# A change to a kernel

A Trainium2 kernel in raw Bass. Each change is traced through the code before it is run; then its result is given, and at the end why.

## The inputs

From the reference program:

~~~python
D_MODEL = 1024
BATCH = 1
SEQ = 512
DEPTH = 2
HEAD_DIM = 64
ROPE_THETA = 10000.0
Q_BLOCK = 128
A_HEADS = 8
A_KV_HEADS = 2
A_WINDOW = 128
B_HEADS = 4
IDX_HEADS = 4
IDX_DIM = 64
IDX_TOPK_MAX = 256
IDX_W_SCALE = (IDX_HEADS * IDX_DIM) ** -0.5
C_HEADS = 4
C_NOPE = 64
C_ROPE = 32
C_V = 64
C_Q_RANK = 256
C_KV_RANK = 128
A_Q = A_HEADS * HEAD_DIM
A_KV = A_KV_HEADS * HEAD_DIM
B_Q = B_HEADS * HEAD_DIM
B_KV = HEAD_DIM
IDX_Q = IDX_HEADS * IDX_DIM
IN_SPLITS = (A_Q, A_KV, A_KV, B_Q, B_KV, B_KV, IDX_Q, IDX_DIM, IDX_HEADS, C_Q_RANK, C_KV_RANK, C_ROPE)
IN_COLS = A_Q + 2 * A_KV + B_Q + 2 * B_KV + IDX_Q + IDX_DIM + IDX_HEADS + C_Q_RANK + C_KV_RANK + C_ROPE
MIX_WIDTH = A_HEADS * HEAD_DIM + B_HEADS * HEAD_DIM + C_HEADS * C_V
N_EXPERTS = 16
N_GROUPS = 4
EXPERTS_PER_GROUP = N_EXPERTS // N_GROUPS
TOP_K = 2
D_EXPERT = 256
DEEPNORM_ALPHA = (2 * DEPTH) ** 0.25
DEEPNORM_BETA = (8 * DEPTH) ** -0.25
LN_EPS = 1e-5
RMS_EPS = 1e-6
N_A_LAYERS = DEPTH // 2
def setup_inputs(seed=0):
    out = dict(first_inputs(seed))
    for name, value in second_inputs(seed + 1).items():
        if name != "x":
            out[name + "_2"] = value
    return out
def setup_inputs(seed=0):
    import zlib
    import numpy as np
    out = dict(_drawn_inputs(seed))
    spreads = {}
    factors = {'attn_sinks': 6.903, 'c_q_norm_g': 8.0, 'c_kv_norm_g': 8.0}
    for name, (base, spread) in spreads.items():
        noise = np.random.default_rng([zlib.crc32(name.encode()), seed]).standard_normal(out[name].shape)
        drawn = base * np.exp(spread * noise) if base else spread * noise
        out[name] = __import__('jax').numpy.asarray(drawn.astype(out[name].dtype))
    for name, factor in factors.items():
        out[name] = (out[name] * factor).astype(out[name].dtype)
    return out
~~~

## The kernel

This version passes the check below. Parts that the changes do not touch are left out, as marked.

~~~python
from contextlib import ExitStack
import numpy as np
import concourse.bass as bass
from concourse import mybir
F32, F32R, I32 = mybir.dt.float32, mybir.dt.float32r, mybir.dt.int32
ALU = mybir.AluOpType
ACT = mybir.ActivationFunctionType
AX = mybir.AxisListType
P, T, D, L = 128, 512, 1024, 2
KD = D // P
NT = T // P
HD = 64
ALPHA = float((2 * L) ** 0.25)
LN_EPS, RMS_EPS = 1e-5, 1e-6
TOPK = 128
E, TOKG = 16, 4
RING = 2
SLOT = 12 * P + 32
GK = 11
MASKED = -1.0e30
CAUSAL = -1.0e38
TAKEN = -3.0e38
J_ROPE, N_ROPE, J_UP, J_OUT, N_JOBS = 6, 11, 17, 18, 18 + 8 + 96
A_ROPE, A_UP, A_OUT, A_ROUTER, A_MOE, N_ACC = 6, 17, 25, 33, 34, 130
J_MOE = J_OUT + 8
UNITS = 64
UNITS_D = 64 * 1
W_FULL, W_KR, W_VA, W_VB, W_UP, W_DOWN = KD * P, KD * 64, KD * P, KD * 68, 12 * P, GK * P
TWO_PI = (6.28125, 0.0019350051879882812, 3.019916050561733e-07)
PI_BELOW = 3.1415925
def build_program(nc, a, out):
    gates_dram = nc.dram_tensor("gates_scratch", (E, T), F32, kind="Internal").ap()
    keys_dram = [nc.dram_tensor(f"keys_scratch_{n}", (P, KD * T), F32R, kind="Internal").ap() for n in ("hi", "lo")]
    with ExitStack() as ctx:
        cursor = [(nc.sbuf_base + 63) // 64 * 64]
        def sb(name, shape, dt=F32):
            size = int(np.prod(shape[1:])) * 4
            t = nc.alloc_sbuf_tensor_at(name, shape, dt, offset=cursor[0])
            cursor[0] += (size + 31) // 32 * 32
            assert cursor[0] <= nc.sbuf_usable_end, name
            return t
        def flat(t):
            return t[:, :, :].rearrange("p k t -> p (k t)")
        def one(ap, i):
            return ap[bass.ds(i, 1)].rearrange("a p n -> (a p) n")
        x = sb("x", [P, KD, T])
        xs_hi, xs_lo = sb("xs_hi", [P, KD, T], F32R), sb("xs_lo", [P, KD, T], F32R)
        stage = sb("w_stage", [P, RING, SLOT])
        w_hi, w_lo = sb("w_hi", [P, RING, SLOT], F32R), sb("w_lo", [P, RING, SLOT], F32R)
        sum1, sum2, sq = sb("sum1", [P, T]), sb("sum2", [P, T]), sb("squares", [P, 2, T])
# ... lines 51 to 53 left out
        pick = sb("pick", [P, 64])
# ... lines 55 to 70 left out
        va, vb, vc = sb("v_a", [P, NT, P]), sb("v_b", [P, NT, 68]), sb("v_c", [P, NT, 256])
        maskb = sb("mask_b", [P, NT, T])
        rl = sb("index_relu", [P, 2, T])
        prob, probt = sb("prob", [P, 4, T]), sb("prob_t", [P, 2, T])
# ... lines 75 to 88 left out
        dcol = sb("d_cols", [P, 2])
        dq, dv = sb("d_heads", [P, 6, T]), sb("d_v", [P, NT, 384])
        mask_d = sb("mask_d", [P, NT, T + 2 * P])
        dprob, dprobt = sb("d_prob", [P, 2, 768]), sb("d_prob_t", [P, 768])
        dm_hi, dm_lo = sb("d_mix_hi", [P, 4, T], F32R), sb("d_mix_lo", [P, 4, T], F32R)
# ... lines 94 to 97 left out
        ps = ctx.enter_context(nc.psum_tensor("ps", [P, 8, T], F32))
        STAT, RB, MB = 2, 3, 4
        sem = lambda name: ctx.enter_context(nc.semaphore(name))
# ... lines 101 to 107 left out
        consts_made = sem("consts_made")
        tile_ready, xs_hi_done, xs_ready = sem("tile_ready"), sem("xs_hi_done"), sem("xs_ready")
        sq_ready, sq_used = sem("squares_ready"), sem("squares_used")
        x_new, x_landed = sem("x_new"), sem("x_landed")
        stat_in, stat_full, rstd_ready, rb_full = sem("stat_in"), sem("stat_full"), sem("rstd_ready"), sem("rb_full")
# ... lines 113 to 134 left out
        JL, AL = N_JOBS // 2, N_ACC // 2
        SECOND = ["ffn0", "pool", "ffn1", "ffn2", "dilated", "ffn3"]
        PAIRS = {"f": 30, "p": 12, "d": 24}
        JS = {n: L * JL + sum(PAIRS[m[0]] for m in SECOND[:i]) for i, n in enumerate(SECOND)}
        AS = {n: L * AL + JS[n] - L * JL for n in SECOND}
        FILL = {"ffn0": 5, "pool": 6, "pool_out": 7, "ffn1": 8, "ffn2": 9, "dilated": 10, "ffn3": 11}
        NORM = {n: 6 + i for i, n in enumerate(
            ["ffn0", "ffn0_out", "pool", "pool_out", "ffn1", "ffn1_out", "ffn2", "ffn2_out",
             "dilated", "dilated_out", "ffn3", "ffn3_out"])}
        SQ = {n: 8 * (i - 6) + 32 for n, i in NORM.items()}
        X_NEW = {"ffn0": None, "pool": 0, "ffn1": 8, "ffn2": 16, "dilated": 24, "ffn3": 32}
        GAIN = {"ffn0": 0, "ffn0_out": 1, "pool": 2, "pool_out": 3, "ffn1": 4, "ffn1_out": 5, "ffn2": 6,
                "ffn2_out": 7, "dilated": 8, "dilated_out": 9, "ffn3": 10, "ffn3_out": 11, "keys": 12}
        COPIES = 12
        def units():
            for t in range(4):
                for h in range(2):
                    for qt in range(NT):
                        r, k0 = slice(64 * h, 64 * h + 64), max(qt - 1, 0)
                        yield dict(q=heads[r, t, qt * P:qt * P + P], keys=[(heads[r, 4, k0 * P:qt * P + P], 0)],
                                   W=(qt - k0 + 1) * P, mask=mask_a[:, (0 if qt else P):2 * P], scale=0.125,
                                   sink=4 * h + t, v=[va[:, b, 64 * h:64 * h + 64] for b in range(k0, qt + 1)],
                                   row=64 * h, tile=t, at=qt * P)
            for h in range(4):
                for qt in range(NT):
                    yield dict(q=qc[0:96, h, qt * P:qt * P + P], keys=[(kc[0:96, h, 0:qt * P + P], 0)],
                               W=(qt + 1) * P, mask=mask_c[:, (3 - qt) * P:T], scale=96 ** -0.5, sink=None,
                               v=[vc[:, b, 64 * h:64 * h + 64] for b in range(qt + 1)],
                               row=64 * (h % 2), tile=6 + h // 2, at=qt * P)
            for h in range(4):
                for qt in range(NT):
                    r = slice(64 * (h % 2), 64 * (h % 2) + 64)
                    yield dict(q=heads[r, 5 + h // 2, qt * P:qt * P + P], keys=[(heads[r, 7, 0:qt * P + P], 0)],
                               W=(qt + 1) * P, mask=maskb[:, qt, 0:(qt + 1) * P], scale=0.125, sink=None,
                               v=[vb[:, b, 0:64] for b in range(qt + 1)],
                               row=64 * (h % 2), tile=4 + h // 2, at=qt * P)
        def units_d():
            for h in range(2):
                r = slice(64 * h, 64 * h + 64)
                for c in range(4):
                    cols = slice(c * P, c * P + P)
                    yield dict(q=[dq[r, g, cols] for g in range(3)],
                               keys=[(dq[r, 3, :], 0), (dq[r, 4, cols], T), (dq[r, 5, cols], T + P)],
                               W=T + 2 * P, mask=c, scale=0.125, sink=None,
                               v=[dv[:, b, 64 * h:64 * h + 64] for b in range(4)]
                                 + [dv[:, c, g * P + 64 * h:g * P + 64 * h + 64] for g in (1, 2)],
                               row=64 * h, at=c * P)
        def by_class(t, ordered=False):
            return t.rearrange("p (c i) -> p c i", c=4) if ordered else t.rearrange("p (i c) -> p c i", c=4)
        def norm_tile(m):
            return (tmp, rot)[m // 2 % 2][:, m % 2, :]
        UN, UD = list(units()), list(units_d())
        IX = [(qt, h) for qt in range(1, NT) for h in range(4)]
        DEEP = dict(ring=4, scores=3, exps=2, mix=1, o_hi=2, o_lo=3, banks=(2, 3, 0, 1))
        WIDE = dict(ring=2, scores=2, exps=1, mix=0, o_hi=1, o_lo=1, banks=(2, 4))
        waited = sem("waited")
        def hold(eng, sem_, value):
            eng.wait_ge(sem_, value)
            eng.sem_inc(waited, 1)
        block = ctx.enter_context(nc.Block())
        @block.sync
        def _(sp):
            def load(jp, s, n, src):
                sp.wait_ge(w_split, 2 * jp + s + 1)
                sp.dma_start(stage[:, s, 0:n], src).then_inc(w_landed[s], 16)
# ... lines 200 to 234 left out
            for name in SECOND:
                j = JS[name]
                if name[0] == "f":
                    n = int(name[3])
                    for g in range(2):
                        first = 1 if n + g == 0 else 0
                        with sp.Fori(first, GK) as i:
                            for s in range(2):
                                load(j + 15 * g + i, s, W_FULL, one(a["f_gu"], n * 44 + g * 22 + s + 2 * i))
# ... lines 244 to 258 left out
                        load(j, s, W_FULL, a["d_qk"][s])
                    def pair(p):
                        with sp.Fori(1, 3) as i:
                            for s in range(2):
                                load(j + p * 5 + i, s, W_FULL, one(a["d_qk"], p * 6 + 2 * i + s))
                        with sp.Fori(0, 2) as i:
                            for s in range(2):
                                load(j + p * 5 + 3 + i, s, KD * 96, one(a["d_v"], p * 4 + 2 * i + s))
                    with sp.Fori(0, 3) as p:
                        pair(p)
                        for s in range(2):
                            load(j + p * 5 + 5, s, W_FULL, one(a["d_qk"], p * 6 + 6 + s))
                    pair(3)
                    with sp.Fori(0, 4) as i:
                        for s in range(2):
                            load(j + 20 + i, s, 4 * P, one(a["d_out"], 2 * i + s))
            for m in range(0, KD, 2):
                sp.wait_ge(y_final, m + 2)
                sp.dma_start(out[:, m * T:(m + 2) * T], x[:, m:m + 2, :].rearrange("p k t -> p (k t)")).then_inc(out_stored, 16)
            sp.wait_ge(out_stored, 64)
        @block.gpsimd
        def _(pool):
            nc.gpsimd.memset(ones[:, :], 1.0).then_inc(consts_made, 1)
            nc.gpsimd.memset(pick[:, :], 0.0)
            pool.drain()
            for i in range(8):
                nc.gpsimd.memset(pick[:, 9 * i:9 * i + 1], 1.0).then_inc(consts_made, 1)
            with pool.Fori(0, L) as l:
                hold(pool, kr_ready, l + 1)
                for h in range(4):
                    nc.gpsimd.tensor_copy(kc[64:96, h, :], krope[64:96, :]).then_inc(kr_copied, 1)
                hold(pool, gt_copied, l + 1)
                pool.dma_start(gates_dram, gates_t[:, :]).then_inc(gates_stored, 16)
                hold(pool, gates_stored, l * 16 + 16)
                with pool.Fori(0, E) as e:
                    hold(pool, gb_used, l * E + e + 1)
                    pool.dma_start(gb[:, :].rearrange("p (a t) -> p a t", a=1), gates_dram[bass.ds(e, 1), :].partition_broadcast(P)).then_inc(gb_landed, 16)
            hold(pool, place_free, L + 1)
            pool.dma_start(dcol[:, :], a["dcol"]).then_inc(pos_landed, 16)
            pool.dma_start(sum1[:, :].bitcast(I32).rearrange("p (a t) -> p a t", a=1), a["pos"].partition_broadcast(P)).then_inc(pos_landed, 16)
            hold(pool, hk_split, KD)
            for t, d in ((hs_hi, keys_dram[0]), (hs_lo, keys_dram[1])):
                pool.dma_start(d, t[:, GK - KD:GK, :].rearrange("p k t -> p (k t)")).then_inc(hk_stored, 16)
            hold(pool, hk_stored, 32)
            hold(pool, acc_full, 2 * (AS["ffn2"] + 30))
            for t, d in ((ks_hi, keys_dram[0]), (ks_lo, keys_dram[1])):
                pool.dma_start(flat(t), d).then_inc(hk_landed, 16)
            hold(pool, place_free, L + 3)
            pool.dma_start(flat(mask_d), a["mask_d"]).then_inc(mask_landed, 16)
        @block.tensor
        def _(pe):
            def three(o, lh, ll, rh, rl_, start, stop):
                pe.matmul(o, lh, rh, start=start, stop=False)
                pe.matmul(o, lh, rl_, start=False, stop=False)
                return pe.matmul(o, ll, rh, start=False, stop=stop)
            def begin(jp, s, ap, b):
                pe.wait_ge(w_split, 2 * jp + s + 1 + RING)
                pe.wait_ge(acc_free[b], ap + 1)
            def job(jp, s, ap, b, hi, lo, K=KD, M=P, waits=None, before=None):
                begin(jp, s, ap, b)
                for k in range(K):
                    if before is not None:
                        before(k)
                    if waits is not None:
                        pe.wait_ge(waits[0], waits[1] + k + 1)
                    last = three(ps[0:M, b, :], w_hi[:, s, k * M:k * M + M], w_lo[:, s, k * M:k * M + M],
                                 hi[:, k, :], lo[:, k, :], k == 0, k == K - 1)
                last.then_inc(acc_full, 1)
            def turn(n, b, N, bank):
                pe.wait_ge(v_evacuated, n + 1)
                for t in range(NT):
                    last = pe.transpose(ps[:, bank, t * N:t * N + N], rot[0:N, b, t * P:t * P + P], ident[0:N, 0:N])
                last.then_inc(v_turned, 1)
            def stats(n, tables):
                pe.wait_ge(stat_in, n + 1)
                for i, t in enumerate(tables):
                    for q in range(NT):
                        last = pe.matmul(ps[:, STAT, 4 * i + q:4 * i + q + 1], t[:, q * P:q * P + P], ones[:, 0:1],
                                         start=True, stop=True)
                last.then_inc(stat_full, 1)
            def add_stats(n0, m, values=None):
                pe.wait_ge(sq_ready, n0 + m + 1)
                for q in range(NT):
                    at = slice(q * P, q * P + P)
                    if values is not None:
                        pe.matmul(ps[:, STAT, 0:8], values[:, m, at], pick[:, 8 * q + 32:8 * q + 40],
                                  start=m == 0 and q == 0, stop=False)
                    last = pe.matmul(ps[:, STAT, 0:8], sq[:, m % 2, at], pick[:, 8 * q:8 * q + 8],
                                     start=m == 0 and q == 0 and values is None, stop=m == KD - 1 and q == NT - 1)
                last.then_inc(sq_used, 1)
            def with_stats(n0, tile_job, values=None):
                for m in range(KD + 2):
                    if m < KD:
                        tile_job(m)
                    if m >= 2:
                        add_stats(n0, m - 2, values)
            def spread(n, banks):
                pe.wait_ge(rstd_ready, n + 1)
                for i, b in enumerate(banks):
                    for q in range(NT):
                        last = pe.matmul(ps[:, b, q * P:q * P + P],
                                         small[:, 4 * i + q:4 * i + q + 1].to_broadcast([P, P]), ident[:, :],
                                         start=True, stop=True)
                last.then_inc(rb_full, 1)
            def scores(un, n, F):
                b = F["banks"][n % len(F["banks"])]
                q = un["q"] if isinstance(un["q"], list) else [un["q"]]
                for i, (k, at) in enumerate(un["keys"]):
                    w = k.shape[-1]
                    last = pe.matmul(ps[:, b + at // T, at % T:at % T + w], q[i], k, start=True, stop=True)
                last.then_inc(s_full, 1)
            def transposes(un, n, c0, probs, bank, ring):
                pe.wait_ge(p_norm, c0 + n + 1)
                for i in range(un["W"] // P):
                    last = pe.transpose(ps[:, bank + i // 4, (i % 4) * P:(i % 4) * P + P], probs[:, n % ring, i * P:i * P + P],
                                        ident[:, :])
                last.then_inc(pt_full, 1)
            def mix(un, n, c0, probs_t, o):
                pe.wait_ge(pt_copied, c0 + n + 1)
                if n >= 2:
                    pe.wait_ge(o_split, c0 + n - 1)
                nb = un["W"] // P
                for i in range(nb):
                    last = pe.matmul(o, un["v"][i], probs_t[:, i * P:i * P + P], start=(i == 0), stop=(i == nb - 1))
                last.then_inc(o_full, 1)
            def attend(U, c0, F, probs, t_bank, probs_t, o_of):
                N = len(U)
                for n in range(F["scores"]):
                    scores(U[n], n, F)
                for n in range(N + F["mix"]):
                    ahead = n + F["scores"]
                    if ahead < N and F is DEEP:
                        if ahead >= 4:
                            pe.wait_ge(masked, c0 + ahead - 3)
                        scores(U[ahead], ahead, F)
                    if n < N:
                        transposes(U[n], n, c0, probs, t_bank(n), F["ring"])
                    if ahead < N and F is WIDE:
                        scores(U[ahead], ahead, F)
                    m = n - F["mix"]
# ... lines 399 to 402 left out
            with pe.Fori(0, L) as l:
                j, c = l * JL, l * AL
                for i in range(4):
                    job(j + i // 2, i % 2, c + i // 2, i % 2, xs_hi, xs_lo, M=64 if i == 3 else P,
                        waits=(xs_ready, l * 16) if i == 0 else None)
                job(j + 2, 0, c + 2, 0, xs_hi, xs_lo)
                job(j + 2, 1, c + 2, 1, xs_hi, xs_lo, M=68)
                turn(2 * l, 0, P, 5)
                turn(2 * l + 1, 1, 68, 6)
                stats(l, [sum2, sum1])
                with pe.Fori(0, 5) as i:
                    for s in range(2):
                        job(j + 3 + i, s, c + 3 + i, s, xs_hi, xs_lo)
                spread(3 * l, [RB, MB])
                job(j + 8, 0, c + 8, 0, xs_hi, xs_lo)
                pe.wait_ge(w_split, 2 * (j + 8) + 2 + RING)
                for i in range(4):
# ... lines 420 to 441 left out
                for n, (qt, h) in enumerate(IX):
                    if n >= 2:
                        pe.wait_ge(ix_relu, l * len(IX) + n - 1)
                    r = slice(64 * (h % 2), 64 * (h % 2) + 64)
                    pe.matmul(ps[:, 2 + n % 2, 0:(qt + 1) * P], heads[r, 8 + h // 2, qt * P:qt * P + P],
                              heads[r, 10, 0:(qt + 1) * P], start=True, stop=True).then_inc(ix_full, 1)
# ... lines 448 to 452 left out
                attend(UN, u0_, DEEP, prob, lambda n: 4 + n % 2, lambda n: probt[:, n % 2, :],
                       lambda un, n: ps[un["row"]:un["row"] + 64, 6 + n % 2, 0:P])
                hold(pe, o_split, u0_ + UNITS)
                with_stats(l * 16, lambda m: job(j + 9 + m // 2, m % 2, c + 12 + (m + 1) // 2, 1 - m % 2, xs_hi, xs_lo), x)
                spread(3 * l + 1, [RB, MB])
                pe.wait_ge(wr_ready, 1)
                pe.wait_ge(acc_free[1], c + 17)
                for k in range(KD):
                    pe.wait_ge(xs_ready, l * 16 + 8 + k + 1)
                    last = three(ps[0:E, 1, :], wr_hi[:, k * E:k * E + E], wr_lo[:, k * E:k * E + E],
                                 xs_hi[:, k, :], xs_lo[:, k, :], k == 0, k == KD - 1)
                last.then_inc(acc_full, 1)
                hold(pe, logits_copied, l + 1)
                for t in range(NT):
                    last = pe.transpose(ps[:, STAT, t * E:t * E + E], gates_t[:, t * P:t * P + P], ident[0:E, 0:E])
                last.then_inc(logits_full, 1)
                jm, cm = j + J_MOE // 2, c + A_MOE // 2
                def gate_up(q, i):
                    for s in range(2):
                        job(jm + q * 12 + i, s, cm + q * 12 + i, s, xs_hi, xs_lo)
                gate_up(0, 0)
                pe.wait_ge(gates_ready, l + 1)
                for t in range(NT):
                    last = pe.transpose(ps[0:E, STAT, t * P:t * P + P], rt[:, 0, t * E:t * E + E], ident[:, :])
                last.then_inc(gt_full, 1)
                with pe.Fori(0, 3) as q:
                    with pe.Fori(1, 8) as i:
                        gate_up(q, i)
                    with pe.Fori(0, 4) as i:
                        for s in range(2):
                            job(jm + q * 12 + 8 + i, s, cm + q * 12 + 8 + i, s, hs_hi, hs_lo,
                                waits=(h_ready, l * 32 + q * 8) if s == 0 else None)
                    gate_up(q + 1, 0)
                with pe.Fori(1, 8) as i:
                    gate_up(3, i)
                with_stats(l * 16 + 8, lambda m: job(jm + 44 + m // 2, m % 2, cm + 44 + m // 2, m % 2, hs_hi, hs_lo,
                                                     waits=(h_ready, l * 32 + 24) if m == 0 else None), y)
                spread(3 * l + 2, [RB, MB])
            def first_jobs(name, j, c):
                job(j, 0, c, 0, xs_hi, xs_lo, waits=(xs_ready, FILL[name] * 8), before=lambda k: add_stats(SQ[name], k))
                job(j, 1, c, 1, xs_hi, xs_lo, before=lambda k: spread(NORM[name], [RB]) if k == 4 else None)
            def dense(name):
                j, c, n = JS[name], AS[name], int(name[3])
                first_jobs(name, j, c)
                for g in range(2):
                    with pe.Fori(1 - g, GK) as i:
                        for s in range(2):
                            job(j + 15 * g + i, s, c + 15 * g + i, s, xs_hi, xs_lo)
                    h_tiles = (h_ready, 64 + n * 22 + g * GK)
                    if g == 0:
                        with pe.Fori(0, 4) as i:
                            for s in range(2):
                                job(j + 11 + i, s, c + 11 + i, s, hs_hi, hs_lo, K=GK, waits=h_tiles if s == 0 else None)
                with_stats(SQ[name + "_out"],
                           lambda m: job(j + 26 + m // 2, m % 2, c + 26 + m // 2, m % 2, hs_hi, hs_lo, K=GK,
                                         waits=h_tiles if m == 0 else None))
                spread(NORM[name + "_out"], [RB])
            def pooling():
                j, c = JS["pool"], AS["pool"]
                first_jobs("pool", j, c)
                with pe.Fori(1, 4) as i:
                    for s in range(2):
                        job(j + i, s, c + i, s, xs_hi, xs_lo)
                for g in range(4):
                    pe.wait_ge(k_ready, 2 * g + 2)
                    for s in range(2):
                        job(j + 4 + g, s, c + 4 + g, s, po_hi[:, 2 * g:2 * g + 2, :], po_lo[:, 2 * g:2 * g + 2, :], K=2)
                with_stats(SQ["pool_out"], lambda m: job(j + 8 + m // 2, m % 2, c + 8 + m // 2, m % 2, xs_hi, xs_lo,
                                                         waits=(xs_ready, FILL["pool_out"] * 8) if m == 0 else None))
                spread(NORM["pool_out"], [RB])
            def dilated():
                j, c = JS["dilated"], AS["dilated"]
                def pair(p, first):
                    jp, cp = j + p * 5, c + p * 5
                    pe.wait_ge(o_split, L * UNITS + p * 8)
                    for i in range(6):
                        if first and i < 2:
                            if i == 0:
                                first_jobs("dilated", j, c)
                            continue
                        hi, lo = (xs_hi, xs_lo) if i < 3 else (ks_hi, ks_lo)
                        if i == 3:
                            pe.wait_ge(hk_landed, 32)
                        job(jp + i // 2, i % 2, cp + i // 2, i % 2, hi, lo)
                    for i in range(4):
                        job(jp + 3 + i // 2, i % 2, cp + 3 + i // 2, i % 2, ks_hi, ks_lo, M=96)
                        if i >= 1:
                            if i == 3:
# ... lines 541 to 550 left out
                with pe.Fori(1, 4) as p:
                    pair(p, False)
                pe.wait_ge(o_split, L * UNITS + 32)
                with_stats(SQ["dilated_out"],
                           lambda m: job(j + 20 + m // 2, m % 2, c + 20 + m // 2, m % 2, dm_hi, dm_lo, K=4))
                spread(NORM["dilated_out"], [RB])
            dense("ffn0")
            pooling()
            dense("ffn1")
            dense("ffn2")
            dilated()
            dense("ffn3")
        @block.scalar
        def _(act):
            copy = lambda o, i: nc.scalar.activation(o, i, ACT.Copy)
            def split(jp, s, n, free_at=None):
                act.wait_ge(w_landed[s], 16 * jp + 16)
                if free_at is not None:
                    act.wait_ge(acc_full, free_at)
                copy(w_hi[:, s, 0:n], stage[:, s, 0:n]).then_inc(w_hi_done, 1)
            def square(n, s, t):
                act.wait_ge(sq_used, n + 1)
                nc.scalar.activation(sq[:, s:s + 1, :], t, ACT.Square).then_inc(sq_ready, 1)
            def take_x(name):
                for m in range(KD):
                    if X_NEW[name] is not None:
                        act.wait_ge(x_new, X_NEW[name] + m + 1)
                    t, hi = x[:, m, :], xs_hi[:, m, :]
                    if name == "dilated":
                        t, hi = by_class(t), by_class(hi, True)
                    nc.scalar.activation(hi, t, ACT.Identity, scale=ngain[:, GAIN[name], m:m + 1]).then_inc(xs_hi_done, 1)
                    square(SQ[name] + m, m % 2, x[:, m:m + 1, :])
            def layer_norm(f, g):
                for m in range(KD):
                    act.wait_ge(tile_ready, 8 * f + m + 1)
                    for o in (x[:, m, :], xs_hi[:, m, :]):
                        last = nc.scalar.activation(o, norm_tile(m), ACT.Identity, bias=lng[:, g + 1, m:m + 1],
                                                    scale=lng[:, g, m:m + 1])
                    last.then_inc(xs_hi_done, 1)
            def rotate(c2, b, full):
                act.wait_ge(acc_full, c2 + 1)
                for h in range(4):
                    last = copy(rot[32 * h:32 * h + 32, b, :], ps[32 * (h ^ 1):32 * (h ^ 1) + 32, b, :])
                last.then_inc(rot_ready, 1)
            def exps(un, n, c0, probs, ring):
                b = n % ring
                act.wait_ge(masked, c0 + n + 1)
                if un["sink"] is not None:
                    nc.scalar.activation(col[:, b, 2:3], nsink[:, un["sink"]:un["sink"] + 1], ACT.Exp,
                                         bias=col[:, b, 0:1], scale=-1.0)
                nc.scalar.activation(probs[:, b, 0:un["W"]], probs[:, b, 0:un["W"]], ACT.Exp, bias=col[:, b, 0:1],
                                     scale=-1.0, accum_out=col[:, b, 1:2]).then_inc(p_exp, 1)
            def attend(U, c0, F, probs, probs_t, t_bank, o_of, hi_of):
                N = len(U)
                for n in range(F["exps"]):
                    exps(U[n], n, c0, probs, F["ring"])
                for n in range(N + F["o_hi"]):
                    if n + F["exps"] < N:
                        exps(U[n + F["exps"]], n + F["exps"], c0, probs, F["ring"])
                    if n < N:
                        W = U[n]["W"]
# ... lines 612 to 621 left out
            def silu_pair(jp, ap, n, s0, s1, scaled=None):
                split(jp + 1, 0, s0, 2 * ap + 1)
                if scaled is not None:
                    act.wait_ge(gate_scaled, scaled + 1)
                    nc.scalar.activation(sg[:, :], tmp[:, 0, :], ACT.Silu).then_inc(sg_ready, 1)
                else:
                    act.wait_ge(sg_used, n + 1)
                    nc.scalar.activation(sg[:, :], ps[:, 0, :], ACT.Silu).then_inc(sg_ready, 1)
                    act.drain().then_inc(acc_free[0], 1)
                split(jp + 1, 1, s1, 2 * ap + 2)
            def down_squares(n0, j1, c1, n_w, n_next, Y=y):
                with act.Fori(0, 3) as i:
                    for s in range(2):
                        split(j1 + i, s, n_w, 2 * (c1 + i) + s + 1)
                        act.wait_ge(acc_free[s], c1 + 2 + i)
                        square(n0 + 2 * i + s, s, Y[:, bass.ds(2 * i + s, 1), :])
                if n_next is not None:
                    split(j1 + 3, 0, n_next, 2 * (c1 + 3) + 1)
                for s in range(2):
                    act.wait_ge(acc_free[s], c1 + 5)
                    square(n0 + 6 + s, s, Y[:, 6 + s:7 + s, :])
                if n_next is not None:
                    split(j1 + 3, 1, n_next, 2 * (c1 + 3) + 2)
            act.wait_ge(x_landed, 16)
            for m in range(KD):
                copy(xs_hi[:, m, :], x[:, m, :]).then_inc(xs_hi_done, 1)
            split(0, 0, W_FULL)
            split(0, 1, W_FULL)
            act.wait_ge(const_landed, 144)
            copy(wr_hi[:, :], wr[:, :]).then_inc(wr_hi_done, 1)
            with act.Fori(0, L) as l:
# ... lines 653 to 666 left out
                for s, N, o in ((0, P, va), (1, 68, vb)):
                    act.wait_ge(v_turned, 2 * l + s + 1)
                    copy(flat(o), ps[:, 5 + s, 0:NT * N]).then_inc(act_copied, 1)
                with act.Fori(0, 4) as i:
                    for s in range(2):
# ... lines 672 to 700 left out
                attend(UN, l * UNITS, DEEP, prob, lambda n: probt[:, n % 2, :], lambda n: 4 + n % 2,
                       lambda un, n: ps[un["row"]:un["row"] + 64, 6 + n % 2, 0:P],
                       lambda un: xs_hi[un["row"]:un["row"] + 64, un["tile"], un["at"]:un["at"] + P])
                for m in range(KD):
                    split(j + 10 + m // 2, m % 2, W_FULL, 2 * (c + 12) + m + 2)
# ... lines 706 to 711 left out
                act.wait_ge(logits_full, l + 1)
                nc.scalar.activation(rt[:, 1, :], ps[:, STAT, 0:NT * E], ACT.Tanh, scale=0.5).then_inc(r_tanh, 1)
                act.wait_ge(gt_full, l + 1)
                copy(gates_t[:, :], ps[0:E, STAT, :]).then_inc(gt_copied, 1)
                act.preload_act_table(ACT.Silu)
                jm, cm = j + J_MOE // 2, c + A_MOE // 2
                def gate_up(q):
                    with act.Fori(0, 8) as i:
                        silu_pair(jm + q * 12 + i, cm + q * 12 + i, l * 32 + q * 8 + i, W_FULL, W_FULL)
# ... lines 721 to 727 left out
                layer_norm(2 * l + 2, 2)
            def dense(name, last=False):
                j, c, n = JS[name], AS[name], int(name[3])
                take_x(name)
                if name == "ffn0":
                    for i in range(2):
                        act.wait_ge(tab_in, i + 1)
                        nc.scalar.activation(dtab[:, i, :], dtab[:, i, :], ACT.Sin).then_inc(tab_done, 1)
                if name == "ffn2":
                    for m in range(KD):
                        act.wait_ge(hk_ready, m + 1)
                        copy(by_class(hs_hi[:, GK - KD + m, :], True), by_class(y[:, m, :])).then_inc(hk_hi_done, 1)
                act.preload_act_table(ACT.Silu)
                for g in range(2):
                    jg, c_g, n_g = j + 15 * g, c + 15 * g, 64 + 22 * n + GK * g
                    with act.Fori(0, GK - 1) as i:
                        silu_pair(jg + i, c_g + i, n_g + i, W_FULL, W_FULL, n_g - 64 + i)
                    silu_pair(jg + 10, c_g + 10, n_g + 10, W_DOWN, W_DOWN, n_g - 64 + 10)
                    if g == 0:
                        with act.Fori(0, 3) as i:
                            for s in range(2):
                                split(jg + 12 + i, s, W_DOWN, 2 * (c_g + 11 + i) + s + 1)
                        for s in range(2):
                            split(jg + 15, s, W_FULL, 2 * (c_g + 14) + s + 1)
                down_squares(SQ[name + "_out"], j + 27, c + 26, W_DOWN, None if last else W_FULL)
            dense("ffn0")
            j, c = JS["pool"], AS["pool"]
            take_x("pool")
# ... lines 756 to 760 left out
            for m in range(8):
                n_w = 2 * P if m < 6 else W_FULL
                split(j + 5 + m // 2, m % 2, n_w, 2 * c + 8 + m + 1)
                act.wait_ge(tile_ready, 8 * (1 + 2 * L) + m + 1)
                copy(xs_hi[:, m, :], tmp[:, m % 2, :]).then_inc(xs_hi_done, 1)
            down_squares(SQ["pool_out"], j + 9, c + 8, W_FULL, W_FULL)
            dense("ffn1")
            dense("ffn2")
            j, c = JS["dilated"], AS["dilated"]
            take_x("dilated")
            act.preload_act_table(ACT.Exp)
            with act.Fori(0, 4) as p:
# ... lines 773 to 786 left out
                attend(UD, L * UNITS + p * 8, WIDE, dprob, lambda n: dprobt[:, :], lambda n: 6,
                       lambda un, n: ps[un["row"]:un["row"] + 64, n % 2, 0:P],
                       lambda un: dm_hi[un["row"]:un["row"] + 64, bass.ds(p, 1), un["at"]:un["at"] + P])
            down_squares(SQ["dilated_out"], j + 21, c + 20, 4 * P, W_FULL, yd)
            dense("ffn3", last=True)
        @block.vector
        def _(v):
            V = nc.vector
            tt, ts, stt = V.tensor_tensor, V.tensor_scalar, V.scalar_tensor_tensor
            def split(jp, s, n):
                v.wait_ge(w_hi_done, 2 * jp + s + 1)
                tt(w_lo[:, s, 0:n], stage[:, s, 0:n], w_hi[:, s, 0:n].bitcast(F32), ALU.subtract).then_inc(w_split, 1)
            def norm_columns(n, kind, n0, half=False):
                if kind == "c":
                    v.drain().then_inc(stat_in, 1)
                    v.wait_ge(stat_full, n0 + 1)
                else:
                    v.wait_ge(sq_used, n0 + KD + 2)
                r, mean, var, t = small[:, 0:8], small[:, 8:12], small[:, 16:24], small[:, 24:32]
                w = 8 if kind == "c" else 4
# ... lines 807 to 836 left out
                v.drain().then_inc(rstd_ready, 1)
            def norm(n, kind, n0, half=False, meanwhile=None):
                norm_columns(n, kind, n0, half)
                if meanwhile is not None:
                    meanwhile()
                hold(v, rb_full, n + 1)
            def layer_norm(n, f, src, n0, meanwhile=None):
                norm(n, "ln", n0, meanwhile=meanwhile)
                for i in range(KD + 3):
                    if i < KD:
                        tt(norm_tile(i), src[:, i, :], ps[:, RB, :], ALU.mult)
                    if 1 <= i <= KD:
                        tt(norm_tile(i - 1), norm_tile(i - 1), ps[:, MB, :], ALU.add).then_inc(tile_ready, 1)
                    if i >= 3:
                        m = i - 3
                        v.wait_ge(xs_hi_done, 8 * f + m + 1)
                        tt(xs_lo[:, m, :], x[:, m, :], xs_hi[:, m, :].bitcast(F32), ALU.subtract).then_inc(xs_ready, 1)
                    v.drain()
            def rope(a2, r, b, dst, cos, sin):
                v.wait_ge(acc_full, a2 + 1)
                v.wait_ge(rot_ready, r + 1)
                tt(dst, ps[:, b:b + 1, :], cos, ALU.mult)
                tt(tmp[:, b:b + 1, :], rot[:, b:b + 1, :], sin, ALU.mult).then_inc(acc_free[b], 1)
                v.drain()
                tt(dst, dst, tmp[:, b:b + 1, :], ALU.add).then_inc(heads_ready, 1)
            def mask_scores(un, n, c0, F, probs):
                b, W, bank = n % F["ring"], un["W"], F["banks"][n % len(F["banks"])]
                if n >= F["ring"]:
                    v.wait_ge(pt_full, c0 + n - F["ring"] + 1)
                hold(v, s_full, c0 + n + 1)
                src = ps[:, bank, 0:W] if F is DEEP else ps[:, bank:bank + 2, :].rearrange("p b t -> p (b t)")[:, 0:W]
                m = un["mask"] if F is DEEP else mask_d[:, un["mask"], :]
                init = 3.0e38 if un["sink"] is None else nsink[:, un["sink"]:un["sink"] + 1]
                V.tensor_tensor_reduce(probs[:, b, 0:W], src, m, -un["scale"], init, ALU.add, ALU.min,
                                       col[:, b, 0:1]).then_inc(masked, 1)
            def attend(U, c0, F, probs, o_of, hi_of, lo_of, between=None):
                N = len(U)
                def low(m):
                    if 0 <= m < N:
                        v.wait_ge(o_hi_done, c0 + m + 1)
                        tt(lo_of(U[m]), o_of(U[m], m), hi_of(U[m]).bitcast(F32), ALU.subtract).then_inc(o_split, 1)
                for n in range(F["exps"]):
                    mask_scores(U[n], n, c0, F, probs)
                for n in range(N + F["o_lo"]):
# ... lines 881 to 894 left out
                    if n < N:
                        W = U[n]["W"]
# ... lines 897 to 900 left out
            def out_tile(ap, s, m, Y, add):
                v.wait_ge(acc_full, 2 * ap + s + 1)
                ym = Y[:, bass.ds(m, 1), :]
                if add:
                    tt(ym, ym, ps[:, s:s + 1, :], ALU.add).then_inc(acc_free[s], 1)
                else:
                    ts(ym, ps[:, s:s + 1, :], 1.0, None, ALU.mult).then_inc(acc_free[s], 1)
            def out_tiles(j1, c1, n_w, more, Y, add, tile=None):
                tile = tile or out_tile
                with v.Fori(0, 3) as i:
                    for s in range(2):
                        split(j1 + i, s, n_w)
                        tile(c1 + i, s, 2 * i + s, Y, add)
                if more:
                    split(j1 + 3, 0, W_FULL)
                for s in range(2):
                    tile(c1 + 3, s, 6 + s, Y, add)
            def router():
# ... lines 919 to 958 left out
                tt(rt[:, 0, :].rearrange("p (t e) -> p t e", e=E), rt[:, 6, :].rearrange("p (t e) -> p t e", e=E),
                   inv.unsqueeze(2).to_broadcast([P, NT, E]), ALU.mult).then_inc(gates_ready, 1)
            def scale_gate(ap):
                v.wait_ge(acc_full, 2 * ap + 1)
                tt(tmp[:, 0, :], ps[:, 0, :], rstd[:, :], ALU.mult).then_inc(acc_free[0], 1)
                v.drain().then_inc(gate_scaled, 1)
            def hidden(ap, n, k, gate=None, last_of_gate=False, scaled=False):
                v.drain()
                if scaled:
# ... lines 968 to 994 left out
            for m in range(KD):
                v.wait_ge(xs_hi_done, m + 1)
                tt(xs_lo[:, m, :], x[:, m, :], xs_hi[:, m, :].bitcast(F32), ALU.subtract).then_inc(xs_ready, 1)
            split(0, 0, W_FULL)
            split(0, 1, W_FULL)
# ... lines 1000 to 1002 left out
            with v.Fori(0, L) as l:
# ... lines 1004 to 1062 left out
                B_MASKED = 48 - DEEP["exps"]
# ... lines 1064 to 1091 left out
                def experts(q):
                    with v.Fori(0, 4) as e:
                        for f in range(2):
                            for s in range(2):
                                split(jm + q * 12 + 1 + 2 * e + f, s, W_FULL)
                            hidden(cm + q * 12 + 2 * e + f, l * 32 + q * 8 + 2 * e + f, 2 * e + f,
                                   gate=(l * 16 + q * 4 + e) * 16 + 16, last_of_gate=(f == 1))
# ... lines 1099 to 1108 left out
            def low_part(name, m):
                v.wait_ge(xs_hi_done, 8 * FILL[name] + m + 1)
                t, hi, lo = x[:, m, :], xs_hi[:, m, :].bitcast(F32), xs_lo[:, m, :]
                if name == "dilated":
                    t, hi, lo = by_class(t), by_class(hi, True), by_class(lo, True)
                stt(lo, t, ngain[:, GAIN[name], m:m + 1], hi, ALU.mult, ALU.subtract).then_inc(xs_ready, 1)
            def statistics(name):
                norm(NORM[name], "rms", SQ[name])
                V.tensor_copy(rstd[:, :], ps[:, RB, :])
                v.drain()
            def residual(name, t, half, meanwhile, after):
                norm(NORM[name], "rms", SQ[name], half, meanwhile)
                for m in range(KD + (3 if after else 1)):
                    if m < KD:
                        stt(tmp[:, m % 2, :], t[:, m, :], ngain[:, GAIN[name], m:m + 1], ps[:, RB, :], ALU.mult, ALU.mult)
                    if 1 <= m <= KD:
                        tt(x[:, m - 1, :], x[:, m - 1, :], tmp[:, (m - 1) % 2, :], ALU.add).then_inc(x_new if after else y_final, 1)
                    if after and m >= 3:
                        low_part(after, m - 3)
                    v.drain()
                if after:
                    statistics(after)
            def dense(name, after, last=False):
                j, c, n = JS[name], AS[name], int(name[3])
                for g in range(2):
                    jg, c_g = j + 15 * g, c + 15 * g
                    n_g = 64 + 22 * n + GK * g
                    def gate_up(i0, i1):
                        with v.Fori(i0, i1) as i:
                            split(jg + 1 + i, 0, W_FULL)
                            scale_gate(c_g + i)
                            split(jg + 1 + i, 1, W_FULL)
                            hidden(c_g + i, n_g + i, i, scaled=True)
                    if name == "ffn0" and g == 0:
                        angles()
                    if name == "ffn2" and g == 0:
                        keys_input()
                        gate_up(0, GK - KD)
                        v.wait_ge(hk_stored, 32)
                        gate_up(GK - KD, GK - 1)
                    else:
                        gate_up(0, GK - 1)
                    split(jg + GK, 0, W_DOWN)
                    scale_gate(c_g + GK - 1)
                    split(jg + GK, 1, W_DOWN)
                    hidden(c_g + GK - 1, n_g + GK - 1, GK - 1, scaled=True)
                    if name == "ffn0" and g == 0:
                        v.wait_ge(tab_done, 2)
                        ts(dtab[:, 1, :], dtab[:, 1, :], dcol[:, 1:2], None, ALU.mult)
                    out_tiles(jg + 12, c_g + GK, W_DOWN, not (last and g == 1), y, g == 1)
                    if g == 0:
                        split(jg + 15, 1, W_FULL)
                if name == "ffn0":
                    v.drain().then_inc(place_free, 1)
                residual(name + "_out", y, True, None if last else lambda: split(j + 30, 1, W_FULL), after)
# ... lines 1164 to 1185 left out
            def keys_input():
                for m in range(KD):
                    stt(y[:, m, :], x[:, m, :], ngain[:, GAIN["keys"], m:m + 1], ps[:, RB, :], ALU.mult, ALU.mult).then_inc(hk_ready, 1)
                for m in range(KD):
                    v.wait_ge(hk_hi_done, m + 1)
                    k = GK - KD + m
                    tt(by_class(hs_lo[:, k, :], True), by_class(y[:, m, :]), by_class(hs_hi[:, k, :], True).bitcast(F32),
                       ALU.subtract).then_inc(hk_split, 1)
# ... lines 1194 to 1226 left out
            for m in range(KD):
# ... lines 1228 to 1230 left out
                ts(tmp[:, m % 2, :], ps[:, m % 2, :], pgain[:, m:m + 1], None, ALU.mult).then_inc(tile_ready, 1)
                v.wait_ge(xs_hi_done, 8 * FILL["pool_out"] + m + 1)
                v.sem_inc(acc_free[m % 2], 1)
                tt(xs_lo[:, m, :], tmp[:, m % 2, :], xs_hi[:, m, :].bitcast(F32), ALU.subtract).then_inc(xs_ready, 1)
            out_tiles(j + 9, c + 8, W_FULL, True, y, False)
            residual("pool_out", y, False, lambda: split(j + 12, 1, W_FULL), "ffn1")
# ... lines 1237 to 1260 left out
            def back_in_order(ap, s, m, Y, add):
                v.wait_ge(acc_full, 2 * ap + s + 1)
                ts(Y[:, bass.ds(m, 1), :].rearrange("p a (i c) -> p a c i", c=4),
                   ps[:, s:s + 1, :].rearrange("p a (c i) -> p a c i", c=4), 1.0, None, ALU.mult).then_inc(acc_free[s], 1)
# ... lines 1265 to 1267 left out
def tiles(w):
    k = w.shape[0] // P
    return w.reshape(k, P, -1).transpose(1, 0, 2).reshape(P, -1)
def columns(w):
    return np.stack([tiles(w[:, i:i + P]) for i in range(0, w.shape[1], P)])
def rope_rows(rows, dim, positions):
    inv = (1.0 / (np.float32(10000.0) ** (np.arange(0, dim, 2, dtype=np.float32) / dim))).astype(np.float32)
    return positions.astype(np.float32)[None, :] * inv[rows][:, None]
# ... lines 1276 to 1306 left out
def lay_out(i):
# ... lines 1308 to 1341 left out
    F = i["ffn_w_gate_2"].shape[-1]
# ... lines 1343 to 1357 left out
def kernel(**inputs):
    import concourse.bacc as bacc
    from concourse.bass_utils import run_bass_kernel_spmd
    nc = bacc.Bacc("TRN2", target_bir_lowering=False, num_devices=1)
    arrays = lay_out({n: np.asarray(v) for n, v in inputs.items()})
    args = {n: nc.dram_tensor(f"in_{n}", v.shape, mybir.dt.from_np(v.dtype), kind="ExternalInput").ap()
            for n, v in arrays.items()}
    out = nc.dram_tensor("out_hT", (P, KD * T), F32, kind="ExternalOutput").ap()
    build_program(nc, args, out)
    r = run_bass_kernel_spmd(nc, [{f"in_{n}": v for n, v in arrays.items()}], core_ids=[0])
    got = np.asarray(r.results[0]["out_hT"])
    return got.reshape(P, KD, T).transpose(2, 1, 0).reshape(1, T, D)
~~~

## The check

Each version is built for the chip and then run in the instruction-level simulator with its race detector on. The run must end, and the outputs must be finite and agree with the reference within bounds. A version can fail by a data race, a semaphore race, a deadlock, NaN or inf, wrong values, a read of memory that it has not written, or a refusal by the build. The simulator fills memory that was never written with NaN and refuses most reads of bytes that still belong to an earlier tile. The race detector takes semaphore waits and drains, with what follows from them, as order. Queue order serves between TensorE's matmuls and transposes, except in the row-tile case below; on another engine it does not order a compute instruction's write after an earlier compute instruction's read, whatever the distance. It also counts as data races, when nothing orders them, two engines on one PSUM bank and 32-partition quadrant, reads included; two matmuls from different row tiles of one tiling mode into one bank and quadrant; and two Pool instructions in which different Q7 cores both read or both write the same 16 partitions, the cores being counted from each operand's start partition. A wait on an engine's compute instruction covers its earlier compute instructions. Most reads of SBUF or PSUM bytes last written under another tensor's name are refused, padding included.

## Change 1, to the kernel above

~~~diff
--- before.py
+++ after.py
@@ -283,28 +283,45 @@
             pool.drain()
             for i in range(8):
                 nc.gpsimd.memset(pick[:, 9 * i:9 * i + 1], 1.0).then_inc(consts_made, 1)
+            sums = lambda o, t, first: (nc.gpsimd.tensor_copy(o, t) if first else nc.gpsimd.tensor_tensor(o, o, t, ALU.add))
+            def add_up(n0, values=None):
+                for m in range(KD - 2):
+                    hold(pool, sq_ready, n0 + m + 1)
+                    if values is not None:
+                        sums(sum1[:, :], values[:, m, :], m == 0)
+                    sums(sum2[:, :], sq[:, m % 2, :], m == 0)
+                    pool.drain().then_inc(sq_used, 1)
             with pool.Fori(0, L) as l:
                 hold(pool, kr_ready, l + 1)
                 for h in range(4):
                     nc.gpsimd.tensor_copy(kc[64:96, h, :], krope[64:96, :]).then_inc(kr_copied, 1)
+                add_up(l * 16, x)
                 hold(pool, gt_copied, l + 1)
                 pool.dma_start(gates_dram, gates_t[:, :]).then_inc(gates_stored, 16)
                 hold(pool, gates_stored, l * 16 + 16)
                 with pool.Fori(0, E) as e:
                     hold(pool, gb_used, l * E + e + 1)
                     pool.dma_start(gb[:, :].rearrange("p (a t) -> p a t", a=1), gates_dram[bass.ds(e, 1), :].partition_broadcast(P)).then_inc(gb_landed, 16)
+                add_up(l * 16 + 8, y)
+            add_up(SQ["ffn0"])
             hold(pool, place_free, L + 1)
             pool.dma_start(dcol[:, :], a["dcol"]).then_inc(pos_landed, 16)
             pool.dma_start(sum1[:, :].bitcast(I32).rearrange("p (a t) -> p a t", a=1), a["pos"].partition_broadcast(P)).then_inc(pos_landed, 16)
+            for name in ("ffn0_out", "pool", "pool_out", "ffn1", "ffn1_out", "ffn2"):
+                add_up(SQ[name])
             hold(pool, hk_split, KD)
             for t, d in ((hs_hi, keys_dram[0]), (hs_lo, keys_dram[1])):
                 pool.dma_start(d, t[:, GK - KD:GK, :].rearrange("p k t -> p (k t)")).then_inc(hk_stored, 16)
             hold(pool, hk_stored, 32)
+            add_up(SQ["ffn2_out"])
             hold(pool, acc_full, 2 * (AS["ffn2"] + 30))
             for t, d in ((ks_hi, keys_dram[0]), (ks_lo, keys_dram[1])):
                 pool.dma_start(flat(t), d).then_inc(hk_landed, 16)
+            add_up(SQ["dilated"])
             hold(pool, place_free, L + 3)
             pool.dma_start(flat(mask_d), a["mask_d"]).then_inc(mask_landed, 16)
+            for name in ("dilated_out", "ffn3", "ffn3_out"):
+                add_up(SQ[name])
         @block.tensor
         def _(pe):
             def three(o, lh, ll, rh, rl_, start, stop):
@@ -336,22 +353,26 @@
                         last = pe.matmul(ps[:, STAT, 4 * i + q:4 * i + q + 1], t[:, q * P:q * P + P], ones[:, 0:1],
                                          start=True, stop=True)
                 last.then_inc(stat_full, 1)
-            def add_stats(n0, m, values=None):
-                pe.wait_ge(sq_ready, n0 + m + 1)
-                for q in range(NT):
-                    at = slice(q * P, q * P + P)
-                    if values is not None:
-                        pe.matmul(ps[:, STAT, 0:8], values[:, m, at], pick[:, 8 * q + 32:8 * q + 40],
-                                  start=m == 0 and q == 0, stop=False)
-                    last = pe.matmul(ps[:, STAT, 0:8], sq[:, m % 2, at], pick[:, 8 * q:8 * q + 8],
-                                     start=m == 0 and q == 0 and values is None, stop=m == KD - 1 and q == NT - 1)
-                last.then_inc(sq_used, 1)
+            def norm_sums(n0, values=None):
+                for m in (None, KD - 2, KD - 1):
+                    if m is None:
+                        pe.wait_ge(sq_used, n0 + KD)
+                    else:
+                        pe.wait_ge(sq_ready, n0 + m + 1)
+                    for q in range(NT):
+                        at = slice(q * P, q * P + P)
+                        if values is not None:
+                            pe.matmul(ps[:, STAT, 0:8], sum1[:, at] if m is None else values[:, m, at],
+                                      pick[:, 8 * q + 32:8 * q + 40], start=m is None and q == 0, stop=False)
+                        last = pe.matmul(ps[:, STAT, 0:8], sum2[:, at] if m is None else sq[:, m % 2, at],
+                                         pick[:, 8 * q:8 * q + 8], start=m is None and q == 0 and values is None,
+                                         stop=m == KD - 1 and q == NT - 1)
+                    if m is not None:
+                        last.then_inc(sq_used, 1)
             def with_stats(n0, tile_job, values=None):
-                for m in range(KD + 2):
-                    if m < KD:
-                        tile_job(m)
-                    if m >= 2:
-                        add_stats(n0, m - 2, values)
+                for m in range(KD):
+                    tile_job(m)
+                norm_sums(n0, values)
             def spread(n, banks):
                 pe.wait_ge(rstd_ready, n + 1)
                 for i, b in enumerate(banks):
@@ -489,7 +510,7 @@
                                                      waits=(h_ready, l * 32 + 24) if m == 0 else None), y)
                 spread(3 * l + 2, [RB, MB])
             def first_jobs(name, j, c):
-                job(j, 0, c, 0, xs_hi, xs_lo, waits=(xs_ready, FILL[name] * 8), before=lambda k: add_stats(SQ[name], k))
+                job(j, 0, c, 0, xs_hi, xs_lo, waits=(xs_ready, FILL[name] * 8), before=lambda k: norm_sums(SQ[name]) if k == KD - 1 else None)
                 job(j, 1, c, 1, xs_hi, xs_lo, before=lambda k: spread(NORM[name], [RB]) if k == 4 else None)
             def dense(name):
                 j, c, n = JS[name], AS[name], int(name[3])
@@ -575,6 +596,8 @@
                 for m in range(KD):
                     if X_NEW[name] is not None:
                         act.wait_ge(x_new, X_NEW[name] + m + 1)
+                    else:
+                        act.wait_ge(xs_ready, 8 * (FILL[name] - 1) + m + 1)
                     t, hi = x[:, m, :], xs_hi[:, m, :]
                     if name == "dilated":
                         t, hi = by_class(t), by_class(hi, True)
~~~

### Trace

1. Hunks in order.
- Pool: new `add_up(n0, values)`. It touches `sum1`, `sum2`, `sq`, `x`, `y`, `sq_ready` and `sq_used`, and is placed once per norm.
- PE: `add_stats` becomes `norm_sums`, which reads `sum1`, `sum2`, the last two `sq` tiles, the last two tiles of `values` where given, and `pick`, and writes bank `STAT` = 2. `with_stats` now runs all eight jobs first.
- `first_jobs`: the sums are issued once, before k = 7.
- ACT `take_x`: a wait on `xs_ready` where `X_NEW` is None, which is ffn0 only.

2. Counts on `sq_used`. `square(n)` waits `sq_used, n + 1`, and `norm_columns` waits `n0 + KD + 2`; both fit a start value of 2, whose increment is on an unprinted line. For n0 = 0, Pool adds one for each of m = 0..5, so the value goes from 2 to 8. PE waits `n0 + KD` = 8, which is exactly all six. PE then adds two, reaching 10, which is what V waits for. Per norm the total is still 8. SQ["ffn0"] = 8*(6-6)+32 = 32 follows two layers of 16, and SQ["ffn3_out"] = 120 is the last.

3. Can two engines' increments meet one wait? ACT's waits for m = 0..7 are 1..8. Waits 3..8 are met by Pool's m = 0..5 in order; PE cannot add before 8. The risk is at the next norm: `square(8)` waits 9, which PE's m = 6 increment alone meets, so Pool could seemingly add before PE's m = 7. V, however, waits 10 before the norm is used. The layer's second set of squares follows hidden tiles made after that norm. Layer norm's ACT waits `tile_ready`, issued by V after `norm`. `take_x` waits `x_new`, also after V's norm. The `_out` squares wait `acc_free`, which V increments after `statistics(after)`. So all PE increments precede every next-norm square, and hence Pool's next increment. The mixed semaphore stays ordered.

4. The `sq` slots. m = 2 overwrites slot 0 after `sq_used >= 3`, which is Pool's `pool.drain().then_inc` after reading m = 0. m = 6 needs 7, Pool's m = 4; m = 7 needs 8, Pool's m = 5. Tiles 6 and 7 remain for PE, which waits `sq_ready` n0+7 and n0+8. Nothing overwrites them before PE's increments, by step 3.

5. `sum1` and `sum2` between engines. m = 0 copies, so nothing unwritten is read; m = 1..5 add in place on all 128 partitions. Each m ends in a drain, as the Trainium skill's GPSIMD page warns that consecutive Pool instructions are no barrier between Q7 cores; here each core also stays on its own partitions. PE reads after the sixth drain. The next Pool write waits a next-norm `sq_ready`, which follows V's wait for PE's final increment. The earlier use, `stats(l, [sum2, sum1])`, is read by PE well before the out jobs; Pool's first square of that norm descends from V's `acc_free` increment for a later PE job. V's next-layer use follows its own norm wait. All operands are F32 in SBUF, so Pool never touches PSUM.

6. Does the position DMA overwrite `sum1` too soon? It is issued after `add_up(SQ["ffn0"])`, whose first hold needs an ffn0 square. That square is behind `layer_norm(4)`, hence after PE read `sum1` for n0 = 24. The ffn0 and later norms pass no `values`, so only `sum2` is written and the positions survive. `angles` is left out; ffn0's norm is finished before it is called, and ffn0_out squares come after it.

7. Do `x` and `y` change under Pool? `sq_ready` of tile m follows ACT's square of it, which in `down_squares` follows V's `acc_free` for that tile. Overwrites of `x` by ACT's layer norm, or later writes of `y`, follow V's wait for 8 further increments, which includes Pool's drains. The attention half's squares are on left-out lines.

8. Can Pool's single queue block? Per layer: copies of krope, sums of n0 = 16l, gates, sixteen broadcasts, sums of 16l+8. The kernel produces them in that order: the final down jobs follow the last expert's gate. After the loop, ffn0 squares need no positions, since `take_x` precedes ACT's `tab_in` waits. ffn0_out comes after the position loads; ffn2's sums precede `keys_input`, which V runs after `statistics("ffn2")`. ffn2_out's sums need no `ks_hi`; PE's last increment of `acc_full` follows the jobs, not `norm_sums`. Sums for dilated precede the mask load, and its first squares need no mask. The place of the `place_free` increments is partly unprinted. No cycle shows.

9. PE in `first_jobs`. Before k = 7 it needs `xs_ready` only up to k = 6, then sq_used n0+8 and sq_ready n0+8. ACT's take_x m = 7 depends on x_new and Pool. V's `low_part` waits only `xs_hi_done`, and V reaches `statistics` afterwards. The chain advances. The open accumulation is in bank 0 while sums go to bank 2, so `start` clears no bits of the job.

10. `STAT` group. With values, start falls on the `sum1` matmul at q = 0, without on `sum2`; stop is at m = 7, q = 3. `pick` has ones at 9i: slice 8q.. marks column q, slice 8q+32.. marks column q+4. The sums are tiles 0..5 plus 6 plus 7, each once. An earlier reader of the bank is ordered by PE's `rstd_ready` waits, by `o_split`, or by `h_ready` behind the gates.

11. Waits removed with `add_stats`: ACT's `sq_used` used to imply PE progress, and, likely, PE's `begin` implied V's `w_split` after layer norm. For ffn0, ACT rewrites `xs_hi[m]` while V may still compute `xs_lo` of fill 4. The new `xs_ready, 8*(5-1)+m+1` = 33..40 is precisely V's fill-4 tile m, since fill 0 ends at 8. V needs only the already issued layer-norm `xs_hi_done`, so this cannot block. The other fills of `take_x` have `x_new`, incremented by V after its earlier reads and after PE's norm. In `down_squares`, `w_hi` rewrites keep their own `acc_full` waits and `Y` keeps `acc_free`.

12. Weighing: no fault follows from the printed lines. The riskiest new access is ACT's ffn0 rewrite of `xs_hi`, closed by the new `xs_ready` wait; next is Pool's write of `sum2`, closed by V's full-count wait on `sq_used`. The residual risk is an unprinted use of `sum1` or `sum2` as scratch, or an ordering in omitted lines that rested on PE's old increments. The forecast is a pass.

Verdict before the run: it passes the check (chance of passing: 83 in 100).

### Result

The version passed the check.

## Why change 1 passed

A near version failed with a data race:

~~~text
RaceCondition: Single-core race (core 0)
WRITE(xs_hi_50) without proper synchronization with prior op READ(xs_hi_50) which is DVE instruction #1871, but this WRITE is only synchronized with DVE instructions through #1870.
Prior Instruction I-12863 : DVE TensorTensor wait:S[xs_hi_done]>=R[DVE_tmp_12860] out=[dt.float32r@xs_lo_51_set+2560:[[4096, 128], [1, 512]]] in=[dt.float32@x_49_set+2560:[[4096, 128], [1, 512]], dt.float32@xs_hi_50_set+2560:[[4096, 128], [1, 512]]] op=AluOpType.subtract  update:S[xs_ready]++1
[cut]
~~~

From that version to this one:

~~~diff
--- before.py
+++ after.py
@@ -597,4 +597,6 @@
                     if X_NEW[name] is not None:
                         act.wait_ge(x_new, X_NEW[name] + m + 1)
+                    else:
+                        act.wait_ge(xs_ready, 8 * (FILL[name] - 1) + m + 1)
                     t, hi = x[:, m, :], xs_hi[:, m, :]
                     if name == "dilated":
~~~

The weak place is ffn0's `take_x`, where ACT rewrites `xs_hi` while V may still be in the last `layer_norm`, reading it for `xs_lo`. `X_NEW["ffn0"]` is `None`, so no `x_new` wait applies.

ACT's earlier `tile_ready` waits cover only part. V signals tile 7 at i = 8, before that trip's subtract of tile 5, so only the subtracts of tiles 0 to 4 are behind the signal. The near version's message fits: the read at offset 2560 is tile 2560 / 512 = 5, and ordering stops one DVE instruction short. The writer is cut from the message; the repair's only added wait runs in ffn0's `take_x` and removes the fault, so the writer is `take_x`'s `xs_hi` activation.

Before the change, `square` for m = 3 waited for `sq_used` 36. PE gave that in `add_stats` at k = 1, after waiting for `xs_ready` 41, past all of fill 4 (33 to 40). Pool's increments follow only `sq_ready` and carry no such order.

The added `act.wait_ge(xs_ready, 8 * (FILL[name] - 1) + m + 1)` waits for 33 to 40, V's subtract of the same tile. The deciding rule is the check's: order comes from waits and drains. The simulator's pass settles nothing about a chip.

The trace in hindsight. The forecast was right. Step 11 decided it: it found the `xs_hi` rewrite and recounted the new waits as 33..40, fill 4's tiles. Its account of the lost protection, "PE's `begin` implied V's `w_split` after layer norm", is wrong: V makes that split before layer norm; the printed `xs_ready` wait in `job`, 41 at k = 0, gave the order. It also did not see that only tiles 5 to 7 were exposed. Steps 2, 6, 7 and 8 lean on unprinted lines for the start value, `angles`, the attention squares and `place_free`. The pass settles for the simulator the doubts over `sum1` and `sum2` and over Pool's queue blocking.

To carry over. When semaphore increments move from one engine to another, list what the old engine had waited for before each increment, and check that every buffer rewrite that relied on that order is still ordered after the last reader by semaphore waits or drains, or what follows from them.
